# A change to a kernel

A Trainium2 kernel in Tile. Each change is traced through the code before it is run; then its result is given, and at the end why.

## The inputs

From the reference program:

~~~python
D_MODEL = 1024
BATCH = 1
SEQ = 512
DEPTH = 2
SSM_HEAD_DIM = 64
SSM_HEADS = D_MODEL // SSM_HEAD_DIM
SSM_WIDTH = SSM_HEADS * SSM_HEAD_DIM
SSM_GROUPS = 2
SSM_STATE = 128
SSM_CONV = 7
SSM_CHUNK = 128
ATTN_HEAD_DIM = 64
ATTN_HEADS = D_MODEL // ATTN_HEAD_DIM
ATTN_KV_HEADS = ATTN_HEADS // 4
ATTN_WIDTH = ATTN_HEADS * ATTN_HEAD_DIM
KV_WIDTH = ATTN_KV_HEADS * ATTN_HEAD_DIM
WINDOW = 128
ATTN_BLOCK = 128
KEY_SPAN = ATTN_BLOCK + 2 * WINDOW
REL_BUCKETS = 32
REL_MAX_DIST = 128
MIX_WIDTH = SSM_WIDTH + ATTN_WIDTH
D_FF = 256 * ((8 * D_MODEL // 3 + 255) // 256)
FFN_CONV = 3
NORM_EPS = 1e-6
BC_WIDTH = SSM_GROUPS * SSM_STATE
CONV_CH = SSM_WIDTH + 2 * BC_WIDTH
Z_END = SSM_WIDTH
XBC_END = Z_END + CONV_CH
DT_END = XBC_END + 2 * SSM_HEADS
Q_END = DT_END + ATTN_WIDTH
K_END = Q_END + KV_WIDTH
IN_COLS = K_END + KV_WIDTH
kernel_name = "hymba_ssd_swa_convffn_encoder"
_drawn_inputs = setup_inputs
def setup_inputs(seed: int = 0) -> dict:
    key = jax.random.key(seed)
    ks = jax.random.split(key, 20)
    f32 = jnp.float32
    def nrm(k, shape, scale):
        return jax.random.normal(k, shape, f32) * scale
    dt0 = jnp.exp(jax.random.uniform(ks[6], (DEPTH, 2, SSM_HEADS), f32,
                                     math.log(1e-3), math.log(1e-1)))
    return {
        "x": nrm(ks[0], (BATCH, SEQ, D_MODEL), 1.0),
        "rel_bias": nrm(ks[1], (REL_BUCKETS, ATTN_HEADS), 0.5),
        "norm1_w": 1.0 + nrm(ks[2], (DEPTH, D_MODEL), 0.05),
        "w_in": nrm(ks[3], (DEPTH, D_MODEL, IN_COLS), D_MODEL ** -0.5),
        "conv_w": nrm(ks[4], (DEPTH, SSM_CONV, CONV_CH), SSM_CONV ** -0.5),
        "conv_b": nrm(ks[5], (DEPTH, CONV_CH), 0.01),
        "dt_bias": dt0 + jnp.log(-jnp.expm1(-dt0)),
        "a_log": jnp.log(jax.random.uniform(ks[7], (DEPTH, 2, SSM_HEADS), f32, 1.0, 16.0)),
        "d_skip": 1.0 + nrm(ks[8], (DEPTH, SSM_HEADS), 0.1),
        "ssm_norm_w": 1.0 + nrm(ks[9], (DEPTH, SSM_WIDTH), 0.05),
        "attn_sink": nrm(ks[10], (DEPTH, ATTN_HEADS), 0.5),
        "w_out": nrm(ks[11], (DEPTH, MIX_WIDTH, D_MODEL), MIX_WIDTH ** -0.5),
        "norm2_w": 1.0 + nrm(ks[12], (DEPTH, D_MODEL), 0.05),
        "w_up": nrm(ks[13], (DEPTH, D_MODEL, 2 * D_FF), D_MODEL ** -0.5),
        "ffn_conv_w": nrm(ks[14], (DEPTH, FFN_CONV, D_FF), FFN_CONV ** -0.5),
        "ffn_conv_b": nrm(ks[15], (DEPTH, D_FF), 0.01),
        "w_down": nrm(ks[16], (DEPTH, D_FF, D_MODEL), D_FF ** -0.5),
        "final_norm_w": 1.0 + nrm(ks[17], (D_MODEL,), 0.05),
    }
def setup_inputs(seed=0):
    import zlib
    import numpy as np
    out = dict(_drawn_inputs(seed))
    spreads = {}
    factors = {'conv_b': 3.829, 'attn_sink': 8.0, 'ffn_conv_b': 8.0}
    for name, (base, spread) in spreads.items():
        noise = np.random.default_rng([zlib.crc32(name.encode()), seed]).standard_normal(out[name].shape)
        drawn = base * np.exp(spread * noise) if base else spread * noise
        out[name] = __import__('jax').numpy.asarray(drawn.astype(out[name].dtype))
    for name, factor in factors.items():
        out[name] = (out[name] * factor).astype(out[name].dtype)
    return out
~~~

## The kernel

This version passes the check below.

~~~python
from contextlib import ExitStack
import concourse.bass as bass
import concourse.tile as tile
from concourse import mybir
from concourse._compat import with_exitstack
F32 = mybir.dt.float32
F32R = mybir.dt.float32r
AF = mybir.ActivationFunctionType
ALU = mybir.AluOpType
PSUM = bass.MemoryType.PSUM
DRAM = bass.MemoryType.DRAM
P = 128
L = 512
NT = L // P
D = 1024
KT = D // P
DEPTH = 2
GROUPS = 2
GH = 8
HD = 64
SSM_W = 1024
X0 = 1024
B0 = 2048
C0 = 2304
DT0 = 2560
Q0 = 2592
K0 = 3616
V0 = 3872
NKV = 4
FF = 2816
FT = FF // P
SPAN = 384
NEG = -1.0e30
EPS = 1e-6
LAG = 2
TAIL = 3
WBUF = 3
RBUF = 3
RATE_A = 1.2
RATE_S = 1.4
@with_exitstack
def encoder_kernel(
    ctx: ExitStack,
    tc: tile.TileContext,
    x_in: bass.AP,
    rel_bias: bass.AP,
    norm1_w: bass.AP,
    w_in: bass.AP,
    conv_w: bass.AP,
    conv_b: bass.AP,
    dt_bias: bass.AP,
    a_log: bass.AP,
    d_skip: bass.AP,
    ssm_norm_w: bass.AP,
    attn_sink: bass.AP,
    w_out: bass.AP,
    norm2_w: bass.AP,
    w_up: bass.AP,
    ffn_conv_w: bass.AP,
    ffn_conv_b: bass.AP,
    w_down: bass.AP,
    final_norm_w: bass.AP,
    onehot: bass.AP,
    out: bass.AP,
):
    nc = tc.nc
    mm, turn128 = nc.tensor.matmul, nc.tensor.transpose
    V, S, G = nc.vector, nc.scalar, nc.gpsimd
    def f(ap):
        return ap.bitcast(F32)
    def pool(name, **kw):
        return tc.tile_pool(name=name, **kw)
    cp = ctx.enter_context(pool("const", bufs=1))
    rawp = ctx.enter_context(pool("raw", bufs=RBUF))
    wp = ctx.enter_context(pool("wsplit", bufs=WBUF))
    tp = ctx.enter_context(pool("acts", bufs=9))
    xp = ctx.enter_context(pool("stream", bufs=4))
    smp = ctx.enter_context(pool("small", bufs=4))
    dp = ctx.enter_context(pool("dram", bufs=1, space=DRAM))
    psd = ctx.enter_context(pool("psd", bufs=4, space=PSUM))
    pss = ctx.enter_context(pool("pss", bufs=4, space=PSUM))
    uid = [0]
    def nm(s):
        uid[0] += 1
        return f"{s}_{uid[0]}"
    def dense_bank():
        return psd.tile([P, 512], F32, tag="d", name=nm("pd"))
    def small_bank():
        return pss.tile([P, 512], F32, tag="s", name=nm("psm"))
    units = []
    raws = {}
    splits = {}
    order = {}
    scaled = {}
    pos = {"raw": 0, "split": 0}
    def take(key):
        idx = order[key]
        with tc.high_priority():
            prep_split(idx + WBUF)
            prep_raw(idx + WBUF + RBUF - 1)
        return splits.pop(key)
    def kcols(w, kt0, nkt, c0, ncol):
        return w[kt0 * P : (kt0 + nkt) * P, c0 : c0 + ncol].rearrange("(k p) c -> p k c", p=P)
    def multi_unit(w, kt0, nkt, cols):
        tot = sum(c[1] for c in cols)
        pieces = []
        off = 0
        for c0, ncol in cols:
            pieces.append((kt0, nkt, c0, ncol, off, tot))
            off += ncol
        return pieces
    def prep_raw(n):
        while pos["raw"] < min(n, len(units)):
            key, (w, pieces) = units[pos["raw"]]
            raw = rawp.tile([P, 1024], F32, tag="raw", name=nm("raw"))
            for kt0, nkt, c0, ncol, off, pitch in pieces:
                dst = raw[:, : nkt * pitch].rearrange("p (k c) -> p k c", k=nkt)
                nc.sync.dma_start(dst[:, :, off : off + ncol], kcols(w, kt0, nkt, c0, ncol))
            raws[key] = raw
            pos["raw"] += 1
    def prep_split(n):
        while pos["split"] < min(n, len(units)):
            prep_raw(pos["split"] + 1)
            key, (w, pieces) = units[pos["split"]]
            used = pieces[0][1] * pieces[0][5]
            raw = raws.pop(key)
            hi = wp.tile([P, 1024], F32R, tag="whi", name=nm("whi"))
            lo = wp.tile([P, 1024], F32R, tag="wlo", name=nm("wlo"))
            if key in scaled:
                n = used // len(scaled[key])
                for k, col in enumerate(scaled[key]):
                    ks, wcol = slice(k * n, (k + 1) * n), nprm[:, col, key[0] : key[0] + 1]
                    S.activation(hi[:, ks], raw[:, ks], AF.Copy, scale=wcol)
                    V.scalar_tensor_tensor(lo[:, ks], raw[:, ks], wcol, f(hi[:, ks]), ALU.mult, ALU.subtract)
            else:
                S.copy(hi[:, :used], raw[:, :used])
                V.tensor_tensor(lo[:, :used], raw[:, :used], f(hi[:, :used]), ALU.subtract)
            splits[key] = (hi, lo)
            pos["split"] += 1
    def add_unit(key, w, kt0, nkt, cols):
        order[key] = len(units)
        units.append((key, (w, multi_unit(w, kt0, nkt, cols))))
    for i in range(DEPTH):
        wi, wo, wu, wd = w_in[i], w_out[i], w_up[i], w_down[i]
        for j, (k0, n) in enumerate(((0, 3), (3, 3), (6, 2))):
            add_unit((i, "vdt", j), wi, k0, n, [(V0, 256), (DT0, 32)])
        def pair(name, cols):
            for j in range(2):
                add_unit((i, name, j), wi, 4 * j, 4, cols)
        pair("k", [(K0, 256)])
        for nme in ("bc0", "q0", "xa0", "q1", "xb0", "q2", "bc1", "q3", "xa1", "xb1"):
            g = int(nme[-1])
            if nme[0] == "q":
                pair(nme, [(Q0 + 256 * g, 256)])
            elif nme[0] == "b":
                pair(nme, [(B0 + P * g, P), (C0 + P * g, P)])
            else:
                pair(nme, [(X0 + 512 * g + 256 * (nme[1] == "b"), 256)])
        for g in range(GROUPS):
            for half in range(2):
                pair(f"z{g}{half}", [(512 * g + 256 * half, 256)])
        for half in range(2):
            for j in range(6):
                kt0 = (8 + 2 * j) if j < 4 else 2 * (j - 4)
                add_unit((i, f"o{half}", j), wo, kt0, 2, [(512 * half, 512)])
                if j >= 4:
                    scaled[i, f"o{half}", j] = (kt0, kt0 + 1)
        for j in range(4):
            add_unit((i, "o2", j), wo, 4 + j, 1, [(0, 1024)])
            scaled[i, "o2", j] = (4 + j,)
        for p in range(FT // 2):
            for nme, c0 in (("g", 0), ("u", FF)):
                for j in range(2):
                    add_unit((i, f"{nme}{p}", j), wu, 4 * j, 4, [(c0 + 256 * p, 256)])
        for j in range(FT):
            add_unit((i, "dn", j), wd, j, 1, [(0, 1024)])
    def tri(name, op, base, cm, step, src):
        t = cp.tile([P, P], F32R, name=name)
        G.affine_select(out=t, in_=src, pattern=[[step, P]], compare_op=op, fill=0.0, base=base, channel_multiplier=cm)
        return t
    x_dram = dp.tile([L, D], F32, name="x_dram")
    def stream_tile():
        return xp.tile([P, D], F32, tag="x4", name=nm("x4"))
    def load_x(src):
        tiles = [stream_tile() for _ in range(NT)]
        for t in range(NT):
            nc.sync.dma_start(tiles[t], src[t * P : (t + 1) * P, :])
        return tiles
    def norm_weight(npool, src):
        wb = npool.tile([P, D], F32, tag="wb", name=nm("wb"), bufs=2)
        nc.sync.dma_start(wb, src.unsqueeze(0).broadcast_to([P, D]))
        return wb
    start = ExitStack()
    start.enter_context(tc.manual_schedule())
    first = ctx.enter_context(ExitStack())
    npool0 = first.enter_context(pool("norm1_0", bufs=1, reuse_waits="tile", side="right"))
    x_sb = [stream_tile() for _ in range(NT)]
    wrow = npool0.tile([1, D], F32, name="wrow")
    nc.scalar.dma_start(wrow, norm1_w[0:1])
    nc.sync.dma_start(x_sb[0], x_in[0:P])
    for t in range(1, NT):
        nc.sync.dma_start(x_sb[t], x_in[t * P : (t + 1) * P])
        prep_raw(t)
    ones = cp.tile([P, P], F32, name="ones")
    G.memset(ones, 1.0)
    warm = cp.tile([P, 1], F32, name="warm")
    S.activation(warm, ones[:, 0:1], AF.Exp)
    ident = cp.tile([P, P], F32, name="ident")
    G.affine_select(out=ident, in_=ones, pattern=[[-1, P]], compare_op=ALU.is_equal, fill=0.0, base=0, channel_multiplier=1)
    mhalf = cp.tile([P, 1], F32, name="mhalf")
    G.memset(mhalf, -0.5)
    wb0 = npool0.tile([P, D], F32, name="wb0")
    for b in range(2):
        psw = small_bank()
        mm(psw, ones[0:1], wrow[:, 512 * b : 512 * b + 512], start=True, stop=True)
        V.tensor_copy(wb0[:, 512 * b : 512 * b + 512], psw)
    def load_toep(g):
        src = table[4 * g : 4 * g + 4].unsqueeze(0).broadcast_to([P, 4, 512])
        nc.gpsimd.dma_start(toep[g].rearrange("h p c -> p h c"), src)
    def setup():
        for dst, row, n, r in ((cprm, crow, 12, DEPTH * 8), (fprm, frow, FT, DEPTH * 4), (nprm, nrow, KT, DEPTH)):
            ps = small_bank()
            pv = ps[:, : n * r].rearrange("p (a b) -> p a b", a=n)
            for j in range(n):
                turn128(pv[:, j, :], row[:, j * P : (j + 1) * P], ident[:r, :r])
            V.tensor_copy(dst, pv)
    def mm3(o, lh, ll, rh, rl, start, stop):
        mm(o, lh, rh, start=start, stop=False)
        mm(o, lh, rl, start=False, stop=False)
        mm(o, ll, rh, start=False, stop=stop)
    def act_tile(dt=F32R):
        return tp.tile([P, 4, L], dt, tag="t8", name=nm("t8"))
    def rstd_of(ss, n, width=1):
        ms = smp.tile([P, width], F32, tag=f"ms{width}", name=nm("ms"))
        G.tensor_scalar(ms, ss, 1.0 / n, EPS, ALU.mult, ALU.add)
        rs = smp.tile([P, width], F32, tag=f"rs{width}", name=nm("rs"))
        G.tensor_tensor(rs, ms, mhalf.broadcast_to([P, width]), ALU.pow)
        return rs
    first_xn = {}
    def first_square(t):
        xn = npool0.tile([P, D], F32, tag="xn", name=nm("xn"), bufs=3)
        ss = smp.tile([P, 1], F32, tag="ss1", name=nm("ss"))
        S.activation(xn, x_sb[t], AF.Square, scale=1.0 / 32.0, accum_out=ss)
        rs = smp.tile([P, 1], F32, tag="rs1", name=nm("rs"))
        G.tensor_scalar(rs, ss, EPS, None, ALU.add)
        G.tensor_tensor(rs, rs, mhalf, ALU.pow)
        first_xn[t] = xn, rs
    def first_scale(t):
        xn, rs = first_xn[t]
        for b in range(2):
            cs = slice(512 * b, 512 * b + 512)
            V.scalar_tensor_tensor(xn[:, cs], x_sb[t][:, cs], rs, wb0[:, cs], ALU.mult, ALU.mult)
    def first_turn(t):
        for b in range(2):
            turn_split(first_xn[t][0], t, b, hT)
    def turn_split(xn, t, b, dst):
        ps = small_bank()
        pv = ps.rearrange("p (k c) -> p k c", k=4)
        for j in range(4):
            kt = 4 * b + j
            turn128(pv[:, j, :], xn[:, kt * P : (kt + 1) * P], ident)
        h, l = dst[b]
        hs, ls = h[:, :, t * P : (t + 1) * P], l[:, :, t * P : (t + 1) * P]
        S.copy(hs, pv)
        V.tensor_tensor(ls, pv, f(hs), ALU.subtract)
    def norm_token(npool, t, wb, dst):
        xn = npool.tile([P, D], F32, tag="xn", name=nm("xn"), bufs=4)
        ss = smp.tile([P, 2], F32, tag="ss", name=nm("ss"))
        halves = [slice(512 * b, 512 * b + 512) for b in range(2)]
        for b, cs in enumerate(halves):
            sq = xn[:, cs]
            if dst is None and b == 0:
                G.tensor_tensor(sq, x_sb[t][:, cs], wb[:, cs], ALU.mult)
                sq = npool.tile([P, 512], F32, tag="sq", name=nm("sq"), bufs=2)
            S.activation(sq, x_sb[t][:, cs], AF.Square, scale=1.0 / 32.0, accum_out=ss[:, b : b + 1])
        rs = smp.tile([P, 1], F32, tag="rs1", name=nm("rs"))
        G.tensor_scalar(rs, ss[:, 0:1], ss[:, 1:2], EPS, ALU.add, ALU.add)
        G.tensor_tensor(rs, rs, mhalf, ALU.pow)
        for b, cs in enumerate(halves):
            if dst is None:
                if b == 0:
                    S.mul(xn[:, cs], xn[:, cs], rs)
                else:
                    V.scalar_tensor_tensor(xn[:, cs], x_sb[t][:, cs], rs, wb[:, cs], ALU.mult, ALU.mult)
                nc.sync.dma_start(out[t * P : (t + 1) * P, cs], xn[:, cs])
            elif b == 0:
                V.scalar_tensor_tensor(xn[:, cs], x_sb[t][:, cs], rs, wb[:, cs], ALU.mult, ALU.mult)
            else:
                S.mul(xn[:, cs], x_sb[t][:, cs], rs)
                G.tensor_tensor(xn[:, cs], xn[:, cs], wb[:, cs], ALU.mult)
        if dst is None:
            return
        for b in range(2):
            turn_split(xn, t, b, dst)
    def ws_part(key, j, acts, banks, w=None, sl=slice(0, L)):
        hi, lo = w or take(key + (j,))
        hv = hi.rearrange("p (k c) -> p k c", k=4)
        lv = lo.rearrange("p (k c) -> p k c", k=4)
        ah, al = acts[j]
        for c in range(2):
            cs = slice(c * P, (c + 1) * P)
            for k in range(4):
                mm3(
                    banks[c][:, sl],
                    hv[:, k, cs],
                    lv[:, k, cs],
                    ah[:, k, sl],
                    al[:, k, sl],
                    start=(j == 0 and k == 0),
                    stop=(j == 1 and k == 3),
                )
    def ws_pair(key, acts, parts=1):
        banks = [dense_bank() for _ in range(2)]
        if parts == 1:
            for j in range(2):
                ws_part(key, j, acts, banks)
        else:
            ws = [take(key + (j,)) for j in range(2)]
            n = L // parts
            for p in range(parts):
                for j in range(2):
                    ws_part(key, j, acts, banks, ws[j], slice(p * n, (p + 1) * n))
        return banks
    def bc_last(ap, n):
        return ap.unsqueeze(2).broadcast_to([P, ap.shape[1], n])
    def conv(dst, src, taps, bias, nt):
        half = nt // 2
        S.activation(dst, src, AF.Identity, bias=bias, scale=taps[half])
        for k in range(nt):
            d = k - half
            if d == 0:
                continue
            lo, hi = max(0, -d), min(L, L - d)
            V.scalar_tensor_tensor(dst[:, lo:hi], src[:, lo + d : hi + d], taps[k], dst[:, lo:hi], ALU.mult, ALU.add)
    class Side:
        def __init__(self):
            self.steps = []
            self.credit = 0.0
        def run(self, gen, rate):
            for _ in gen:
                self.credit = min(self.credit + rate, 2.0)
                while self.credit >= 1.0 and self.steps:
                    self.credit -= 1.0
                    self.steps.pop(0)()
        def finish(self):
            while self.steps:
                self.steps.pop(0)()
    hT = [(act_tile(), act_tile()) for _ in range(2)]
    t_le = tri("t_le", ALU.is_ge, 0, -1, 1, ones)
    t_ge = tri("t_ge", ALU.is_ge, 0, 1, -1, ones)
    t_gt = tri("t_gt", ALU.is_gt, 0, 1, -1, ones)
    t_lt = tri("t_lt", ALU.is_gt, 0, -1, 1, ones)
    behind = t_gt.bitcast(mybir.dt.int32)
    def bcast(name, src, width):
        t = cp.tile([P, width], F32, name=name)
        nc.sync.dma_start(t, src.unsqueeze(0).broadcast_to([P, width]))
        return t
    dtb_all = bcast("dtb_all", dt_bias.rearrange("a b c -> (a b c)"), DEPTH * 32)
    alog_all = bcast("alog_all", a_log.rearrange("a b c -> (a b c)"), DEPTH * 32)
    skip_all = bcast("skip_all", d_skip.rearrange("a b -> (a b)"), DEPTH * 16)
    sink_all = bcast("sink_all", attn_sink.rearrange("a b -> (a b)"), DEPTH * 16)
    expa_all = cp.tile([P, DEPTH * 32], F32, name="expa_all")
    cprm = cp.tile([P, 12, DEPTH * 8], F32, name="cprm")
    fprm = cp.tile([P, FT, DEPTH * 4], F32, name="fprm")
    nprm = cp.tile([P, KT, DEPTH], F32, name="nprm")
    table = dp.tile([16, 512], F32, name="table")
    sums = [dp.tile([NT, 32, P], F32, name=f"sums{i}") for i in range(DEPTH)]
    toep = [dp.tile([4, P, 512], F32, name=f"toep{g}") for g in range(NKV)]
    setupx = ctx.enter_context(ExitStack())
    fp0 = setupx.enter_context(pool("setup", bufs=1, reuse_waits="tile", side="right"))
    rb = fp0.tile([32, 32], F32, name="rb")
    oh = fp0.tile([32, 512], F32, name="oh")
    tb = fp0.tile([32, 512], F32, name="tb")
    G.memset(rb, 0.0)
    G.memset(tb, NEG)
    nc.gpsimd.dma_start(rb[:, :16], rel_bias)
    nc.gpsimd.dma_start(oh, onehot)
    crow = fp0.tile([DEPTH * 8, 1536], F32, name="crow")
    frow = fp0.tile([DEPTH * 4, FF], F32, name="frow")
    nrow = fp0.tile([DEPTH, SSM_W], F32, name="nrow")
    for i in range(DEPTH):
        nc.sync.dma_start(crow[8 * i : 8 * i + 7], conv_w[i])
        nc.sync.dma_start(crow[8 * i + 7 : 8 * i + 8], conv_b[i : i + 1])
        nc.sync.dma_start(frow[4 * i : 4 * i + 3], ffn_conv_w[i])
        nc.sync.dma_start(frow[4 * i + 3 : 4 * i + 4], ffn_conv_b[i : i + 1])
    nc.sync.dma_start(nrow, ssm_norm_w)
    def bias_table():
        ps_tb = small_bank()
        mm(ps_tb[:32, :], rb, oh, start=True, stop=True)
        V.tensor_copy(tb[:, 127:384], ps_tb[:32, 127:384])
        nc.gpsimd.dma_start(table, tb[:16, :])
        load_toep(0)
    for i in range(DEPTH):
        side = Side()
        with ExitStack() as mix:
            ep = mix.enter_context(pool(f"mixer_{i}", bufs=1, reuse_waits="tile"))
            def g_ws(key, acts, done):
                banks = [dense_bank() for _ in range(2)]
                for j in range(2):
                    ws_part(key, j, acts, banks)
                    if j == 1:
                        done(banks)
                    yield
            v_sb = ep.tile([P, NT, 256], F32, name=nm("v"))
            own = ep.tile([P, NT, 2, 16], F32, name=nm("own"))
            dts = ep.tile([P, NT, 32], F32, name=nm("dts"))
            ex = ep.tile([P, 6, NT, 16], F32, name=nm("ex"))
            sd = ep.tile([P, 2, NT, 16], F32, name=nm("sd"))
            run = ep.tile([P, NT, 2, 16], F32, name=nm("run"))
            xdt = ep.tile([P, NT, 32], F32, name=nm("xdt"))
            vb = [dense_bank() for _ in range(NT)]
            def vdt(t, j):
                k0, n = ((0, 3), (3, 3), (6, 2))[j]
                hv, lv = (w[:, : n * 288].rearrange("p (k c) -> p k c", k=n) for w in vw[j])
                sl = slice(t * P, (t + 1) * P)
                for k in range(n):
                    kt = k0 + k
                    ah, al = hT[kt // 4]
                    mm3(vb[t][:, :288], ah[:, kt % 4, sl], al[:, kt % 4, sl], hv[:, k], lv[:, k], kt == 0, kt == KT - 1)
                if j == 2:
                    S.copy(v_sb[:, t, :], vb[t][:, :256])
                    V.tensor_tensor(xdt[:, t, :], vb[t][:, 256:288], dtb_all[:, 32 * i : 32 * i + 32], ALU.add)
            if i == 0:
                first_square(0)
                first_scale(0)
                first_square(1)
                prep_split(1)
                first_turn(0)
                first_scale(1)
                vw = [splits.pop((i, "vdt", 0))]
                vdt(0, 0)
                first_square(2)
                prep_split(2)
                first_turn(1)
                vw.append(splits.pop((i, "vdt", 1)))
                vdt(0, 1)
                vdt(1, 0)
                vdt(1, 1)
                first_scale(2)
                first_square(3)
                prep_split(3)
                prep_raw(WBUF + RBUF)
                vw.append(splits.pop((i, "vdt", 2)))
                first_turn(2)
                first_scale(3)
                vdt(0, 2)
                vdt(1, 2)
                bias_table()
                vdt(2, 0)
                first_turn(3)
                vdt(3, 0)
                prep_split(4)
                vdt(2, 1)
                vdt(3, 1)
                prep_split(5)
                vdt(2, 2)
                vdt(3, 2)
                S.activation(expa_all, alog_all, AF.Exp)
            else:
                vw = [take((i, "vdt", j)) for j in range(3)]
                for t, j in ((t, j) for t in range(NT) for j in range(3)):
                    vdt(t, j)
            sp_e, sp_w, sp_w2, sp_a = (ep.tile([P, NT, 32], F32, name=nm("sp")) for _ in range(4))
            def dt_step():
                V.scalar_tensor_tensor(sp_e, xdt, -1.0, xdt, ALU.mult, ALU.min)
                S.activation(sp_e, sp_e, AF.Exp)
                V.tensor_scalar(sp_w, sp_e, 2.0, None, ALU.add)
                V.reciprocal(sp_w, sp_w)
                V.tensor_tensor(sp_w, sp_w, sp_e, ALU.mult)
                V.tensor_tensor(sp_w2, sp_w, sp_w, ALU.mult)
                V.tensor_scalar(sp_a, sp_w2, 1.0 / 17.0, None, ALU.mult)
                for n in (15, 13, 11, 9, 7, 5, 3):
                    V.scalar_tensor_tensor(sp_a, sp_a, 1.0 / n, sp_w2, ALU.add, ALU.mult)
                V.scalar_tensor_tensor(sp_a, sp_a, 1.0, sp_w, ALU.add, ALU.mult)
                V.tensor_scalar(dts, xdt, 0.0, None, ALU.max)
                V.scalar_tensor_tensor(dts, sp_a, 2.0, dts, ALU.mult, ALU.add)
                V.scalar_tensor_tensor(
                    sp_e,
                    dts,
                    -1.0,
                    expa_all[:, 32 * i : 32 * i + 32].unsqueeze(1).broadcast_to([P, NT, 32]),
                    ALU.mult,
                    ALU.mult,
                )
            def dt_sums():
                ps = small_bank()
                cum = ps[:, : 6 * 64].rearrange("p (n c h) -> p n c h", n=6, c=NT)
                for n, (m, o) in enumerate(
                    ((f(t_le), 0), (f(t_gt), 0), (f(t_ge), 16), (f(t_lt), 16), (ones, 0), (ones, 16))
                ):
                    mm(cum[:, n], m, sp_e[:, :, o : o + 16], start=True, stop=True)
                S.activation(ex, cum, AF.Exp)
                for d in range(2):
                    S.copy(run[:, :, d], cum[:, 2 * d])
                V.tensor_tensor(sd[:, 0], ex[:, 1], dts[:, :, 0:16], ALU.mult)
                V.tensor_tensor(sd[:, 1], ex[:, 3], dts[:, :, 16:32], ALU.mult)
            def dt_rows():
                psr = small_bank()
                for c in range(NT):
                    turn128(psr[:32, c * P : (c + 1) * P], run[:, c].rearrange("p d h -> p (d h)"), ident)
                runT = ep.tile([32, NT, P], F32, name=nm("runT"))
                V.tensor_copy(runT, psr[:32].rearrange("p (c l) -> p c l", c=NT))
                nc.gpsimd.dma_start(sums[i].rearrange("c r l -> r c l"), runT)
            def dt_own():
                V.tensor_scalar(sp_w, dts, 1e-37, None, ALU.max)
                S.activation(sp_a, sp_w, AF.Ln)
                S.activation(sp_w2, sp_a, AF.Exp, scale=-1.0)
                V.tensor_tensor(sp_w, sp_w, sp_w2, ALU.mult)
                V.scalar_tensor_tensor(sp_a, sp_w, -1.0, sp_a, ALU.add, ALU.add)
                V.tensor_tensor(
                    own.rearrange("p c d h -> p c (d h)"), sp_a, run.rearrange("p c d h -> p c (d h)"), ALU.subtract
                )
                V.tensor_tensor(own[:, :, 1], own[:, :, 1], own[:, :, 0], ALU.subtract)
            if i == 0:
                setup()
                setupx.close()
                first.close()
            else:
                dt_step()
            mixA = []
            apx = ExitStack()
            ap = apx.enter_context(pool(f"attn_{i}", bufs=1, reuse_waits="tile"))
            kst_h, kst_l = act_tile(), act_tile()
            def k_done(kb):
                for h in range(NKV):
                    r = (h % 2) * HD
                    src = kb[h // 2][r : r + HD, :]
                    for o in (0, HD):
                        S.copy(kst_h[o : o + HD, h], src)
                    for o in (0, HD):
                        V.tensor_tensor(kst_l[o : o + HD, h], src, f(kst_h[r : r + HD, h]), ALU.subtract)
            keys = g_ws((i, "k"), hT, k_done)
            if i == 0:
                next(keys)
                dt_step()
                for _ in keys:
                    pass
                start.close()
            else:
                side.run(keys, 0)
            class Item:
                pass
            def attn_scores(it):
                g, n = it.g, it.n
                it.j0 = P if n == 0 else 0
                it.j1 = 2 * P if n == NT - 1 else SPAN
                it.k0 = (n - 1) * P + it.j0
                it.w = w = it.j1 - it.j0
                sink4 = sink_all[:, 16 * i + 4 * g : 16 * i + 4 * g + 4]
                m4 = smp.tile([P, 4], F32, tag="m4", name=nm("m4"))
                s4 = ap.tile([P, 4, SPAN + 2], F32, tag="s4", name=nm("s4"), bufs=3)
                G.tensor_copy(s4[:, :, w], sink4)
                for h in range(4):
                    ps = small_bank()
                    q = it.qst[h][:, n * P : (n + 1) * P]
                    mm(ps[:, :w], q, kst_h[:, g, it.k0 : it.k0 + w], start=True, stop=False)
                    mm(ps[:, :w], q, kst_l[:, g, it.k0 : it.k0 + w], start=False, stop=True)
                    V.tensor_tensor_reduce(
                        out=s4[:, h, :w],
                        in0=ps[:, :w],
                        in1=it.bias[h // 2][:, h % 2, it.j0 : it.j1],
                        scale=1.0,
                        scalar=sink4[:, h : h + 1],
                        op0=ALU.add,
                        op1=ALU.max,
                        accum_out=m4[:, h : h + 1],
                    )
                nm4 = smp.tile([P, 4], F32, tag="nm4", name=nm("nm4"))
                V.tensor_scalar(nm4, m4, -1.0, None, ALU.mult)
                den = smp.tile([P, 4], F32, tag="den", name=nm("den"))
                for h in range(4):
                    S.activation(
                        s4[:, h, : w + 1], s4[:, h, : w + 1], AF.Exp, bias=nm4[:, h : h + 1], accum_out=den[:, h : h + 1]
                    )
                rd = smp.tile([P, 4], F32, tag="rd", name=nm("rd"))
                V.reciprocal(rd, den)
                for h in range(4):
                    if h % 2:
                        S.mul(s4[:, h, :w], s4[:, h, :w], rd[:, h : h + 1])
                    else:
                        V.tensor_scalar(s4[:, h, :w], s4[:, h, :w], rd[:, h : h + 1], None, ALU.mult)
                it.s4 = s4
            def attn_turn(it):
                it.pts = []
                for b in range(it.w // P):
                    ps = small_bank()
                    for h in range(4):
                        c = ((h % 2) * 2 + h // 2) * P
                        turn128(ps[:, c : c + P], it.s4[:, h, b * P : (b + 1) * P], ident)
                    pt = ap.tile([P, 512], F32, tag="pt", name=nm("pt"), bufs=4)
                    S.copy(pt, ps)
                    it.pts.append(pt)
            def attn_values(it):
                po = small_bank()
                nb = it.w // P
                for b in range(nb):
                    for c in range(2):
                        mm(
                            po[c * HD : (c + 1) * HD, :256],
                            v_sb[:, it.k0 // P + b, it.g * HD : (it.g + 1) * HD],
                            it.pts[b][:, c * 256 : (c + 1) * 256],
                            start=(b == 0),
                            stop=(b == nb - 1),
                        )
                S.copy(it.mix[:, :, it.n * P : (it.n + 1) * P], po[:, :256].rearrange("p (k c) -> p k c", k=2))
            line = []
            def attn_push(it):
                line.append(it)
                k = len(line)
                if k >= LAG + 2 and line[k - LAG - 2]:
                    attn_values(line[k - LAG - 2])
                if k >= LAG + 1 and line[k - LAG - 1]:
                    attn_turn(line[k - LAG - 1])
                if it:
                    attn_scores(it)
            def g_q(g):
                def done(qb):
                    qst = []
                    for h in range(4):
                        q = ap.tile([P, L], F32R, tag="qst", name=nm("q"), bufs=8)
                        r = (h % 2) * HD
                        src = qb[h // 2][r : r + HD, :]
                        S.mul(q[r : r + HD], src, HD ** -0.5)
                        V.scalar_tensor_tensor(
                            q[HD - r : 2 * HD - r], src, HD ** -0.5, f(q[r : r + HD]), ALU.mult, ALU.subtract
                        )
                        qst.append(q)
                    mixA.append(stream_tile().rearrange("p (k c) -> p k c", k=2))
                    items = []
                    for n in range(NT):
                        it = Item()
                        it.g, it.n, it.qst, it.mix = g, n, qst, mixA[g]
                        items.append(it)
                    def first(items=items):
                        bias = []
                        for b in range(2):
                            bt = ap.tile([P, 2, SPAN], F32, tag="bias", name=nm("bias"), bufs=2)
                            src = bass.AP(
                                tensor=toep[g].tensor,
                                offset=toep[g].offset + 2 * b * P * 512 + 127,
                                ap=[[511, P], [P * 512, 2], [1, SPAN]],
                            )
                            nc.gpsimd.dma_start(bt, src)
                            bias.append(bt)
                        if i == 0 and g < NKV - 1:
                            load_toep(g + 1)
                        for it in items:
                            it.bias = bias
                    first()
                    for it in items:
                        side.steps.append(lambda it=it: attn_push(it))
                yield from g_ws((i, f"q{g}"), hT, done)
            turns = []
            def flush():
                while turns:
                    turns.pop(0)()
            def xbc(g, r):
                def stage(banks, cts, dsts):
                    for bank, ct, dst in zip(banks, cts, dsts):
                        prm = cprm[:, ct, 8 * i : 8 * i + 8]
                        conv(dst, bank, [prm[:, k : k + 1] for k in range(7)], prm[:, 7:8], 7)
                    for dst in dsts:
                        S.activation(dst, dst, AF.Silu)
                def bc_done(banks):
                    bT = ep.tile([P, L], F32, tag="xT", name=nm("bT"), bufs=2)
                    cT = ep.tile([P, L], F32, tag="cT", name=nm("cT"), bufs=2)
                    stage(banks, (8 + g, 10 + g), (bT, cT))
                    r.update(bT=bT, cT=cT)
                    turns.append(bc_turn)
                def bc_turn():
                    bT, cT = r["bT"], r["cT"]
                    ps = small_bank()
                    for c in range(NT):
                        turn128(ps[:, c * P : (c + 1) * P], bT[:, c * P : (c + 1) * P], ident)
                    bk = ep.tile([P, L], F32, tag="bk", name=nm("bk"), bufs=2)
                    S.copy(bk, ps)
                    cb = ep.tile([P, L], F32, tag="cb", name=nm("cb"), bufs=2)
                    ps = small_bank()
                    for c in range(NT):
                        sl = slice(c * P, (c + 1) * P)
                        mm(ps[:, sl], bT[:, sl], cT[:, sl], start=True, stop=True)
                    S.copy(cb, ps)
                    own_cb = smp.tile([P, NT], F32, tag="own_cb", name=nm("own_cb"))
                    for c in range(NT):
                        sl = slice(c * P, (c + 1) * P)
                        junk = ep.tile([P, P], F32, tag="junk", name=nm("junk"), bufs=1)
                        V.scalar_tensor_tensor(
                            junk, ps[:, sl], 1.0, ident, ALU.mult, ALU.mult, accum_out=own_cb[:, c : c + 1]
                        )
                    skf = ep.tile([P, NT, GH], F32, tag="skf", name=nm("skf"), bufs=2)
                    V.tensor_tensor(skf, dts[:, :, 16 + GH * g : 16 + GH * g + GH], bc_last(own_cb, GH), ALU.mult)
                    V.tensor_tensor(
                        skf,
                        skf,
                        skip_all[:, 16 * i + GH * g : 16 * i + GH * g + GH].unsqueeze(1).broadcast_to([P, NT, GH]),
                        ALU.add,
                    )
                    r.update(bk=bk, cb=cb, skf=skf)
                def x_done(b, banks):
                    flush()
                    if b == 0:
                        r["xk"] = act_tile(F32)
                    xk = r["xk"]
                    xTs = [ep.tile([P, L], F32, tag="xT", name=nm("xT"), bufs=2) for _ in range(2)]
                    stage(banks, (4 * g + 2 * b, 4 * g + 2 * b + 1), xTs)
                    for c2, xT in enumerate(xTs):
                        def turn(xT=xT, col=(2 * b + c2) * P):
                            ps = small_bank()
                            for c in range(NT):
                                turn128(ps[:, c * P : (c + 1) * P], xT[:, c * P : (c + 1) * P], ident)
                            S.copy(xk[:, :, col : col + P], ps.rearrange("p (c k) -> p c k", c=NT))
                        turns.append(turn)
                def bc_first(banks):
                    flush()
                    bc_done(banks)
                return [g_ws((i, f"bc{g}"), hT, bc_first)] + [
                    g_ws((i, f"{nme}{g}"), hT, lambda banks, b=b: x_done(b, banks)) for b, nme in enumerate(("xa", "xb"))
                ]
            def g_z(g, r):
                sz = act_tile(F32)
                r["sz"] = sz
                for half in range(2):
                    ws = [take((i, f"z{g}{half}", j)) for j in range(2)]
                    cs = slice(256 * half, 256 * half + 256)
                    for tp in range(2):
                        bank = dense_bank()
                        for t in (2 * tp, 2 * tp + 1):
                            o = bank[:, (t % 2) * 256 : (t % 2) * 256 + 256]
                            sl = slice(t * P, (t + 1) * P)
                            for kt in range(KT):
                                hv, lv = (w.rearrange("p (k c) -> p k c", k=4)[:, kt % 4] for w in ws[kt // 4])
                                ah, al = hT[kt // 4]
                                mm3(o, ah[:, kt % 4, sl], al[:, kt % 4, sl], hv, lv, kt == 0, kt == KT - 1)
                        flush()
                        S.activation(sz[:, 2 * tp : 2 * tp + 2, cs], bank.rearrange("p (t c) -> p t c", t=2), AF.Silu)
                        yield
            mixS = [None, None]
            def ssd_steps(sp, g, r):
                h0 = GH * g
                xk, bk, cT, cb, skf = (r[k] for k in ("xk", "bk", "cT", "cb", "skf"))
                def s2(tag, bufs):
                    return sp.tile([P, 512], F32, tag=tag, name=nm(tag), bufs=bufs)
                def v3(t):
                    return t.rearrange("p (h c) -> p h c", h=GH)
                def v4(t):
                    return t.rearrange("p (h c) -> p h c", h=4)
                prev = [{}, {}]
                def states(step):
                    for d in range(2):
                        c = step if d == 0 else NT - 1 - step
                        nxt = c + 1 if d == 0 else c - 1
                        xf = s2("xf", 2)
                        V.tensor_tensor(v3(xf), v3(xk[:, c]), bc_last(sd[:, d, c, h0 : h0 + GH], HD), ALU.mult)
                        st = s2("st", 6)
                        if step:
                            G.tensor_tensor(v3(st), v3(prev[d][c]), bc_last(ex[:, 4 + d, c, h0 : h0 + GH], HD), ALU.mult)
                        ps = small_bank()
                        mm(ps, bk[:, c * P : (c + 1) * P], xf, start=True, stop=True)
                        if step:
                            V.tensor_tensor(st, st, ps, ALU.add)
                        else:
                            S.copy(st, ps)
                        prev[d][nxt] = st
                rows, ems, pys = {}, {}, {}
                def fetch(u):
                    c, hq = u // 2, 2 * g + u % 2
                    rw = sp.tile([P, 2, 4, P], F32, tag="rows", name=nm("rows"), bufs=3)
                    src = bass.AP(
                        tensor=sums[i].tensor,
                        offset=sums[i].offset + (c * 32 + 4 * hq) * P,
                        ap=[[0, P], [16 * P, 2], [1, 4 * P]],
                    )
                    nc.gpsimd.dma_start(rw.rearrange("p d h l -> p d (h l)"), src)
                    rows[u] = rw
                def decay(u):
                    c, hh = u // 2, h0 + 4 * (u % 2)
                    rw = rows.pop(u)
                    for h in range(4):
                        S.activation(rw[:, 1, h], rw[:, 1, h], AF.Identity, bias=own[:, c, 1, hh + h : hh + h + 1])
                    V.copy_predicated(rw[:, 0], behind.unsqueeze(1).broadcast_to([P, 4, P]), rw[:, 1])
                    for h in range(4):
                        S.activation(rw[:, 0, h], rw[:, 0, h], AF.Exp, bias=own[:, c, 0, hh + h : hh + h + 1])
                    em = s2("em", 3)
                    V.tensor_tensor(
                        v4(em), rw[:, 0], cb[:, c * P : (c + 1) * P].unsqueeze(1).broadcast_to([P, 4, P]), ALU.mult
                    )
                    ems[u] = em
                def inner(u):
                    c, half = u // 2, u % 2
                    if half == 0:
                        pys[c] = small_bank()
                    for h in range(4):
                        hc = (4 * half + h) * HD
                        mm(
                            pys[c][:, hc : hc + HD],
                            ems[u][:, h * P : (h + 1) * P],
                            xk[:, c, hc : hc + HD],
                            start=True,
                            stop=True,
                        )
                def outer(c):
                    y = s2("y", 2)
                    G.tensor_tensor(v3(y), v3(xk[:, c]), bc_last(skf[:, c], HD), ALU.mult)
                    for d in range(2):
                        if c not in prev[d]:
                            continue
                        po = small_bank()
                        mm(po, cT[:, c * P : (c + 1) * P], prev[d][c], start=True, stop=True)
                        yo = s2("yo", 2)
                        V.tensor_tensor(v3(yo), v3(po), bc_last(ex[:, 2 * d, c, h0 : h0 + GH], HD), ALU.mult)
                        G.tensor_tensor(y, y, yo, ALU.add)
                    V.tensor_tensor(y, y, pys[c], ALU.add)
                    sz = r["sz"]
                    V.tensor_tensor(sz[:, c], sz[:, c], y, ALU.mult)
                    ss = smp.tile([P, 1], F32, tag="gss", name=nm("gss"))
                    S.activation(y, sz[:, c], AF.Square, accum_out=ss)
                    rss[c] = rstd_of(ss, 512)
                rss = {}
                def turn(c):
                    sz = r["sz"]
                    if mixS[g] is None:
                        mixS[g] = (act_tile(), act_tile())
                    V.tensor_scalar(sz[:, c], sz[:, c], rss[c], None, ALU.mult)
                    ps = small_bank()
                    pv = ps.rearrange("p (k c) -> p k c", k=4)
                    for j in range(4):
                        turn128(pv[:, j], sz[:, c, j * P : (j + 1) * P], ident)
                    h, l = (m[:, :, c * P : (c + 1) * P] for m in mixS[g])
                    S.copy(h, pv)
                    V.tensor_tensor(l, pv, f(h), ALU.subtract)
                def step(k):
                    if k + 1 in range(8):
                        fetch(k + 1)
                    if k - 1 in range(NT - 1):
                        states(k - 1)
                    if k - 2 in range(8):
                        inner(k - 2)
                    if k - 1 in range(8):
                        decay(k - 1)
                    c, odd = divmod(k - 2, 2)
                    if odd and c in range(NT):
                        outer(c)
                return [lambda k=k: step(k) for k in range(-1, 10)] + [lambda c=c: turn(c) for c in range(NT)]
            r0, r1 = {}, {}
            xs0, xs1 = xbc(0, r0), xbc(1, r1)
            dense = [xs0[0], g_q(0), xs0[1], g_q(1), xs0[2], g_q(2), xs1[0], g_q(3), xs1[1], xs1[2]]
            later = {1: dt_sums, 3: dt_rows, 5: dt_own}
            for n, gen in enumerate(dense):
                side.run(gen, RATE_A if n > 1 else 0)
                if n in later:
                    later[n]()
                if n == 7:
                    side.steps += [lambda: attn_push(None)] * (LAG + 1)
            flush()
            side.finish()
            apx.close()
            spx = ExitStack()
            sp = spx.enter_context(pool(f"ssd_{i}", bufs=1, reuse_waits="tile"))
            side.steps += ssd_steps(sp, 0, r0)
            side.run(g_z(0, r0), RATE_S)
            side.run(g_z(1, r1), RATE_S)
            mixT = []
            for b in range(2):
                h, l = act_tile(), act_tile()
                for k in range(4):
                    a = mixA[2 * b + k // 2][:, k % 2]
                    S.copy(h[:, k], a)
                    V.tensor_tensor(l[:, k], a, f(h[:, k]), ALU.subtract)
                mixT.append((h, l))
            side.steps += ssd_steps(sp, 1, r1)
            x_sb = load_x(x_in if i == 0 else x_dram)
            def g_out(half):
                banks = [dense_bank() for _ in range(NT)]
                for j in range(6):
                    hi, lo = take((i, f"o{half}", j))
                    hv = hi.rearrange("p (k c) -> p k c", k=2)
                    lv = lo.rearrange("p (k c) -> p k c", k=2)
                    for t in range(NT):
                        for k in range(2):
                            kt = 2 * j + k
                            ah, al = mixT[kt // 4] if kt < 8 else mixS[0]
                            sl = slice(t * P, (t + 1) * P)
                            mm3(banks[t], ah[:, kt % 4, sl], al[:, kt % 4, sl], hv[:, k], lv[:, k], kt == 0, kt == 11)
                    if j == 5:
                        for t in range(NT):
                            xs = x_sb[t][:, half * 512 : half * 512 + 512]
                            V.tensor_tensor(xs, xs, banks[t], ALU.add)
                    yield
            for half in range(2):
                side.run(g_out(half), RATE_S)
            side.finish()
            spx.close()
        def token_outer(key, nkt, acts, after):
            banks = [(dense_bank(), small_bank()) for _ in range(NT)]
            def part(t, kts, ws):
                sl = slice(t * P, (t + 1) * P)
                for half in range(2):
                    for kt, (hi, lo) in zip(kts, ws):
                        ah, al = acts(kt)
                        cs = slice(512 * half, 512 * half + 512)
                        mm3(banks[t][half], ah[:, sl], al[:, sl], hi[:, cs], lo[:, cs], kt == 0, kt == nkt - 1)
            for kt in range(nkt - TAIL):
                w = take(key + (kt,))
                for t in range(NT):
                    part(t, (kt,), (w,))
            kts = range(nkt - TAIL, nkt)
            last = [take(key + (kt,)) for kt in kts]
            for t in range(NT):
                part(t, kts, last)
                for half in range(2):
                    xs = x_sb[t][:, half * 512 : half * 512 + 512]
                    V.tensor_tensor(xs, xs, banks[t][half], ALU.add)
                if t:
                    after(t - 1)
            after(NT - 1)
        with ExitStack() as ffn:
            fp = ffn.enter_context(pool(f"ffn_{i}", bufs=1, reuse_waits="tile"))
            h2 = [(act_tile(), act_tile()) for _ in range(2)]
            wb = norm_weight(fp, norm2_w[i])
            token_outer(
                (i, "o2"),
                4,
                lambda kt: (mixS[1][0][:, kt], mixS[1][1][:, kt]),
                lambda t: norm_token(fp, t, wb, h2),
            )
            p_sb = []
            for ft in range(0, FT, 4):
                if ft + 4 <= FT:
                    pt = act_tile(F32)
                    p_sb += [pt[:, k] for k in range(4)]
                else:
                    p_sb += [fp.tile([P, L], F32, name=nm("p")) for _ in range(FT - ft)]
            for p in range(FT // 2):
                gb = ws_pair((i, f"g{p}"), h2, 2 if p == 0 else 1)
                sg = []
                for c in range(2):
                    ft = 2 * p + c
                    prm = fprm[:, ft, 4 * i : 4 * i + 4]
                    s = fp.tile([P, L], F32, tag="sg", name=nm("sg"), bufs=4)
                    conv(s, gb[c], [prm[:, k : k + 1] for k in range(3)], prm[:, 3:4], 3)
                    S.activation(s, s, AF.Silu)
                    sg.append(s)
                ub = ws_pair((i, f"u{p}"), h2)
                for c in range(2):
                    V.tensor_tensor(p_sb[2 * p + c], sg[c], ub[c], ALU.mult)
            cache = {}
            def p_split(kt):
                if kt not in cache:
                    h = fp.tile([P, L], F32R, tag="ph", name=nm("ph"), bufs=3)
                    l = fp.tile([P, L], F32R, tag="pl", name=nm("pl"), bufs=3)
                    S.copy(h, p_sb[kt])
                    V.tensor_tensor(l, p_sb[kt], f(h), ALU.subtract)
                    cache[kt] = (h, l)
                return cache[kt]
            lastw = i == DEPTH - 1
            wb = norm_weight(fp, final_norm_w if lastw else norm1_w[i + 1])
            hT = None if lastw else [(act_tile(), act_tile()) for _ in range(2)]
            def after(t):
                norm_token(fp, t, wb, hT)
                if not lastw:
                    nc.sync.dma_start(x_dram[t * P : (t + 1) * P, :], x_sb[t])
            token_outer((i, "dn"), FT, p_split, after)
_INS = [
    "x", "rel_bias", "norm1_w", "w_in", "conv_w", "conv_b", "dt_bias", "a_log", "d_skip", "ssm_norm_w",
    "attn_sink", "w_out", "norm2_w", "w_up", "ffn_conv_w", "ffn_conv_b", "w_down", "final_norm_w",
]
def _onehot():
    import numpy as np
    starts = (12, 16, 23, 32, 46, 64, 91)
    oh = np.zeros((32, 512), np.float32)
    for m in range(127, 384):
        rel = m - 255
        n = abs(rel)
        b = n if n < 8 else 8 + sum(n >= s for s in starts)
        oh[b + (16 if rel > 0 else 0), m] = 1.0
    return oh
def kernel(**inputs):
    import numpy as _np
    import concourse.bacc as _bacc
    import concourse.tile as _tile
    from concourse import mybir as _mybir
    from concourse.bass_utils import run_bass_kernel_spmd as _run
    nc = _bacc.Bacc("TRN2", target_bir_lowering=False, num_devices=1)
    arrays, args = {}, []
    given = {name: _np.ascontiguousarray(inputs[name]) for name in _INS}
    given["x"] = given["x"].reshape(L, D)
    given["onehot"] = _onehot()
    for name, a in given.items():
        arrays[f"in_{name}_dram"] = a
        args.append(nc.dram_tensor(f"in_{name}_dram", a.shape, _mybir.dt.from_np(a.dtype), kind="ExternalInput").ap())
    args.append(nc.dram_tensor("out_0_dram", (L, D), F32, kind="ExternalOutput").ap())
    with _tile.TileContext(nc) as tc:
        encoder_kernel(tc, *args)
    r = _run(nc, [arrays], core_ids=[0])
    return r.results[0]["out_0_dram"].reshape(1, L, D)
~~~

## The check

Each version is built for the chip and then run in the instruction-level simulator with its race detector on. The run must end, and the outputs must be finite and agree with the reference within bounds. A version can fail by a data race, a semaphore race, a deadlock, NaN or inf, wrong values, a read of memory that it has not written, or a refusal by the build. The simulator fills memory that was never written with NaN and refuses most reads of bytes that still belong to an earlier tile. Tile gives a tile its slot at its first write; tiles of one tag take their slots in the order in which the code first writes them, while other ready work may be reordered; a deadlock over slots is found when the kernel is built.

## Change 1, to the kernel above

~~~diff
--- before.py
+++ after.py
@@ -764,7 +764,7 @@
                 rows, ems, pys = {}, {}, {}
                 def fetch(u):
                     c, hq = u // 2, 2 * g + u % 2
-                    rw = sp.tile([P, 2, 4, P], F32, tag="rows", name=nm("rows"), bufs=3)
+                    rw = sp.tile([P, 2, 4, P], F32, tag="rows", name=nm("rows"), bufs=4)
                     src = bass.AP(
                         tensor=sums[i].tensor,
                         offset=sums[i].offset + (c * 32 + 4 * hq) * P,
@@ -829,8 +829,8 @@
                     S.copy(h, pv)
                     V.tensor_tensor(l, pv, f(h), ALU.subtract)
                 def step(k):
-                    if k + 1 in range(8):
-                        fetch(k + 1)
+                    if k + 2 in range(8):
+                        fetch(k + 2)
                     if k - 1 in range(NT - 1):
                         states(k - 1)
                     if k - 2 in range(8):
@@ -840,7 +840,9 @@
                     c, odd = divmod(k - 2, 2)
                     if odd and c in range(NT):
                         outer(c)
-                return [lambda k=k: step(k) for k in range(-1, 10)] + [lambda c=c: turn(c) for c in range(NT)]
+                fetch(0)
+                fetch(1)
+                return [lambda k=k: step(k) for k in range(10)], [lambda c=c: turn(c) for c in range(NT)]
             r0, r1 = {}, {}
             xs0, xs1 = xbc(0, r0), xbc(1, r1)
             dense = [xs0[0], g_q(0), xs0[1], g_q(1), xs0[2], g_q(2), xs1[0], g_q(3), xs1[1], xs1[2]]
@@ -856,7 +858,8 @@
             apx.close()
             spx = ExitStack()
             sp = spx.enter_context(pool(f"ssd_{i}", bufs=1, reuse_waits="tile"))
-            side.steps += ssd_steps(sp, 0, r0)
+            steps0, turns0 = ssd_steps(sp, 0, r0)
+            side.steps += steps0
             side.run(g_z(0, r0), RATE_S)
             side.run(g_z(1, r1), RATE_S)
             mixT = []
@@ -867,7 +870,8 @@
                     S.copy(h[:, k], a)
                     V.tensor_tensor(l[:, k], a, f(h[:, k]), ALU.subtract)
                 mixT.append((h, l))
-            side.steps += ssd_steps(sp, 1, r1)
+            steps1, turns1 = ssd_steps(sp, 1, r1)
+            side.steps += steps1[:2] + turns0 + steps1[2:] + turns1
             x_sb = load_x(x_in if i == 0 else x_dram)
             def g_out(half):
                 banks = [dense_bank() for _ in range(NT)]
~~~

### Trace

1. Hunks, in order.
 - `fetch`: tag `rows` goes from `bufs=3` to `bufs=4`, each [P,2,4,P] F32, 4096 bytes per partition.
 - `step`: the prefetch moves from `fetch(k + 1)` to `fetch(k + 2)`.
 - Return: `fetch(0)` and `fetch(1)` are issued when `ssd_steps` is called. Steps are k = 0..9 instead of -1..9, and the turns come back as a second list.
 - First caller: only `steps0` goes on `side.steps`; `turns0` is kept back.
 - Second caller: `steps1[:2] + turns0 + steps1[2:] + turns1`. This moves the writes of `mixS[0]` (tag `t8`) and the reads of `rss[c]` (tag `rs1`).

2. Fetch indices. Calls give u=0,1; k=0 gives 2, k=5 gives 7, and k=6 gives 8, which is outside `range(8)`. `decay(k - 1)` pops `rows[0]` at k=1 and `rows[7]` at k=8. `inner(k - 2)` reads `ems[0]` at k=2, written at k=1. `states(k - 1)` runs at k=1,2,3 as before. The dropped k=-1 did only a fetch. Every row set is fetched once and popped once.

3. Slots of `rows`. Does a fetch need a slot whose reader comes later in the code? `fetch(4)` at k=2 takes the slot of u=0, last read by `decay(0)` at k=1. `fetch(7)` at k=5 takes the slot of u=3, decayed at k=4. Group 1's `fetch(0)` takes the slot of group 0's u=4, decayed at k=5. With four buffers every reader precedes the reuse; three would have been one short.

4. Space, in bytes per partition.
 - const about 5696, raw 12288, wsplit 24576, acts 9 × 8192 = 73728, stream 16384, small 10 tags × 4 × 32 = 1280: together 133952.
 - mixer: `v`, `own`, `dts`, `ex`, `sd`, `run`, `xdt` 8192; four `sp` 2048; `runT` 2048; `xT`, `cT`, `bk`, `cb` 16384; `junk` and `skf` 768: 29440. Running total 163392.
 - ssd now: `xf` 4096, `st` 12288, `rows` 16384, `em` 6144, `y` 4096, `yo` 4096 = 47104. Total 210496.
 - The Trainium skill's SBUF page gives about 208 KiB usable, 212992. The attention pool in the same place needs `s4` 18528, `pt` 8192, `qst` 16384, `bias` 6144 = 49248, more than ssd. The peak is unchanged.

5. Credit on entering the ssd phase. The dense runs have two yields each, at rate 0 for n=0,1. From n=2, whichever way 0.8+1.2 rounds at n=4, the second yield of n=7 starts from at least 0.8, caps at 2.0 and runs two of the four fresh steps, leaving credit 0 and two steps. Three `None` pushes make five. n=8 and n=9 run four at 1.2 each, credits 0.2, 0.4, 0.6, 0.8. `finish` runs the last without touching credit. Entry credit is 0.8.

6. `g_z` yields at rate 1.4, eight in all.
 - y1: cap 2.0, runs k=0,1, credit 0.
 - y2: k=2, 0.4. y3: k=3, 0.8. y4: cap, k=4,5, credit 0.
 - y5: k=6. y6: k=7. y7: cap, k=8,9, credit 0.
 - y8: list empty, credit 1.4.

7. Does `outer(c)`, now earlier, read `sz` before it is written? `outer(0)` is at k=3, so y3. `g_z` order is half 0 tp 0, half 0 tp 1, half 1 tp 0, half 1 tp 1. Before y3, `S.activation(sz[:, 2 * tp : 2 * tp + 2, cs], ...)` has written tokens 0 and 1 in both halves. `outer(1)` at k=5 is y4, also covered. `outer(2)` at k=7 is y6, after all of `sz` is written. The margin for `outer(0)` is one yield's own activation, and that is enough.

8. Is `mixS[0]` complete before `g_out` uses it? The use is `mixT[kt // 4] if kt < 8 else mixS[0]`, with kt=8 first at j=4. Six entries (`steps1[0]`, `steps1[1]`, four turns) must run in the yields after j=0..3. Credit starts at 1.4: j=0 caps at 2.0 and runs two, credit 0. j=1 gives 1.4, runs turn 0, 0.4. j=2 gives 1.8, runs turn 1, 0.8. j=3 gives 2.2, capped to 2.0, runs turns 2 and 3. That is exactly six. Rounding does not matter: the capped yields are 0.2 or more above the cap. All four column blocks of `mixS[0]` are traced as written before j=4's matmuls. Layer 1 uses a new `Side` and `side.run(keys, 0)`, so the count is the same.

9. Slots of `rs1`, `bufs=4`. Group 0's four `rss` tiles now live across `steps1[:2]`. In those, k=0 gives `divmod(-2, 2)` = (-1, 0) and k=1 gives (-1, 1); neither c is in `range(NT)`, so no `outer` and no new `rs1` tile. Group 1's first `outer` is at k=3, `steps1[3]`, after the turns. Four tiles suffice.

10. Slots of `t8`, nine. After `g_z(1)`, `hT` and the two `kst` tiles are free, leaving `xk0`, `xk1`, `sz0`, `sz1` and five slots. `mixT` takes four, `mixS[0]` high takes one, and its low part takes the slot of `xk0`, whose last readers, `inner` and `outer` of group 0, ended at k=9 in y7. `steps1[:2]` writes no `t8` tile. `mixS[1]` comes in `turns1`, after `sz0` and `xk1` have had their last reads. No cycle appears.

11. Other pools crossed by the new order. `states(0)` of group 1 writes `st` over group 0's, whose readers ended at k=9. Its small banks are evacuated in the same step. `pys[0]` of group 1 is first taken at k=2, after `turns0`, so no long-held small bank crosses the turns. `em` and `y` are not used in `turn`.

12. The fetches at call time. Group 0's come after `apx.close()`, on `nc.gpsimd`, into the former attention region. The attention's own Pool work precedes them in the code, and Tile supplies the waits. `sums[i]` is written by `dt_rows` at n=3, long before, through the same tensor. A DMA read of DRAM into SBUF is legal from that queue. The keys `xk`, `bk`, `cT`, `cb`, `skf` exist after `flush()`. Group 1's results are complete at its call too.

13. Tail. `turns1` is last in the list and `side.finish()` drains it before `spx.close()`, so `mixS[1]` is complete before `token_outer` reads it. The arithmetic is unchanged throughout.

14. Weighing. No fault was found. The riskiest access is the read of `mixS[0]` at j=4, with zero steps of slack; it closes by `self.credit = min(self.credit + rate, 2.0)`, which yields six steps in four yields. The forecast is that the version passes.

Verdict before the run: it passes the check (chance of passing: 91 in 100).

### Result

The version passed the check. It also gave the right result on a Trainium2 chip.

## Why change 1 passed

A near version read memory that it had not written, or went out of bounds:

~~~text
RuntimeError: Attempt to read data for sbuf tensor t8_1168_4433 (id: 995) accessed memory that's potentially conflicting with
  - t8_13_124 (line 232, id: 22)
~~~

From that version to this one:

~~~diff
--- before.py
+++ after.py
@@ -841,5 +841,7 @@
                     if odd and c in range(NT):
                         outer(c)
-                return [lambda k=k: step(k) for k in range(-2, 10)], [lambda c=c: turn(c) for c in range(NT)]
+                fetch(0)
+                fetch(1)
+                return [lambda k=k: step(k) for k in range(10)], [lambda c=c: turn(c) for c in range(NT)]
             r0, r1 = {}, {}
             xs0, xs1 = xbc(0, r0), xbc(1, r1)
@@ -870,5 +872,5 @@
                 mixT.append((h, l))
             steps1, turns1 = ssd_steps(sp, 1, r1)
-            side.steps += steps1[:3] + turns0 + steps1[3:] + turns1
+            side.steps += steps1[:2] + turns0 + steps1[2:] + turns1
             x_sb = load_x(x_in if i == 0 else x_dram)
             def g_out(half):
~~~

The tightest place is `mixS[0]`, read by `g_out` from j=4 on. Its four column blocks are written by `turns0`, which runs only as credit allows.

Here k=0..9 is ten steps. With 0.8 credit on entry, the eight `g_z` yields run 2,1,1,2,1,1,2 and leave the list empty with 1.4 banked. The yields after j=0..3 then run 2,1,1,2: the six entries of `steps1[:2] + turns0`, ending just before j=4. `return [lambda k=k: step(k) for k in range(10)]`, with the two fetches issued at the call, makes this fit.

The near version has twelve steps, so the eight `g_z` yields run eleven. That leaves one step, then `steps1[:3] + turns0`: eight entries with 0.4 credit. The yields run 1,2,1,1, five in all, so only turn 0 precedes j=4. The matmul then reads columns of `mixS[0]` whose bytes still belong to the previous tile.

`t8_13` counts out as the low half of `hT[1]`; `t8_1168` counts out as the high half of layer 0's `mixS[0]`: `n = used // len(scaled[key])` rebinds the loop bound of `prep_split` at the first scaled unit, so all 230 units have taken their names by then. The rule, from the code and the message: in program order, all the bytes of a tile that a matmul's read covers must have been written before that read, since Tile orders accesses as written and supplies no missing write.

The trace in hindsight. Step 8 decided it: six entries, six steps over j=0..3, none spare. The recount agrees, including the 0.8 entry credit of step 5 and the 1.4 left after step 6. The space sums of step 4 and the slot counts of steps 3, 9 and 10 also recount. The pass shows that the `t8` slots of step 10 gave no deadlock and that nothing was reported on the region reuse of step 12, for this build. The near version's message fits step 10: the high tile of `mixS[0]` takes an `hT` slot.

To carry over. Where side work is paced by credit per yield, a change to the number or order of its steps needs the credit replayed from the entry value up to the first reader, checking that all writer steps have run before that yield.
